# A change to a kernel

A Trainium2 kernel in raw Bass. Each change is traced through the code before it is run; then its result is given, and at the end why.

## The inputs

From the reference program:

~~~python
D_MODEL = 1024
BATCH = 1
SEQ = 256
DEPTH = 2
DEC_BATCH = 1
DEC_SEQ = 512
PAST_LEN = 128
GRID_W = 64
HEAD_DIM = 64
AXIAL_DIM = HEAD_DIM // 2
GQA_HEADS = 8
GQA_KV_HEADS = 2
GQA_GROUP = GQA_HEADS // GQA_KV_HEADS
DIFF_HEADS = 4
DIFF_V_DIM = 2 * HEAD_DIM
GQA_Q = GQA_HEADS * HEAD_DIM
GQA_KV = GQA_KV_HEADS * HEAD_DIM
DIFF_QK = DIFF_HEADS * 2 * HEAD_DIM
DIFF_V = DIFF_HEADS * DIFF_V_DIM
MIX_WIDTH = GQA_Q + DIFF_V
IN_WIDTH = GQA_Q + 2 * GQA_KV + 2 * DIFF_QK + DIFF_V
SPLITS = (GQA_Q, GQA_Q + GQA_KV, GQA_Q + 2 * GQA_KV, GQA_Q + 2 * GQA_KV + DIFF_QK, GQA_Q + 2 * GQA_KV + 2 * DIFF_QK)
D_FF = ((8 * D_MODEL + 3 * 256 - 1) // (3 * 256)) * 256
ROPE_THETA = 10000.0
Q_BLOCK = 128
NORM_EPS = 1e-6
DIFF_NORM_EPS = 1e-5
kernel_name = "hybrid_gqa_axial_diffattn_encoder"
_drawn_inputs = setup_inputs
def setup_inputs(seed: int = 0) -> dict:
    key = jax.random.key(seed)
    ks = jax.random.split(key, 18)
    f32 = jnp.float32
    def gain(k, shape):
        return 1.0 + 0.02 * jax.random.normal(k, shape, f32)
    return {
        "x_prompt": jax.random.normal(ks[0], (BATCH, SEQ, D_MODEL), f32),
        "x_sample": jax.random.normal(ks[1], (DEC_BATCH, DEC_SEQ, D_MODEL), f32),
        "w_in": jax.random.normal(ks[2], (DEPTH, D_MODEL, IN_WIDTH), f32) * D_MODEL ** -0.5,
        "w_out": jax.random.normal(ks[3], (DEPTH, MIX_WIDTH, D_MODEL), f32) * MIX_WIDTH ** -0.5,
        "attn_norm": gain(ks[4], (DEPTH, D_MODEL)),
        "gqa_q_norm": gain(ks[5], (DEPTH, HEAD_DIM)),
        "gqa_k_norm": gain(ks[6], (DEPTH, HEAD_DIM)),
        "diff_lambda_q1": 0.1 * jax.random.normal(ks[7], (DEPTH, HEAD_DIM), f32),
        "diff_lambda_k1": 0.1 * jax.random.normal(ks[8], (DEPTH, HEAD_DIM), f32),
        "diff_lambda_q2": 0.1 * jax.random.normal(ks[9], (DEPTH, HEAD_DIM), f32),
        "diff_lambda_k2": 0.1 * jax.random.normal(ks[10], (DEPTH, HEAD_DIM), f32),
        "diff_sub_norm": gain(ks[11], (DEPTH, DIFF_V_DIM)),
        "ffn_norm": gain(ks[12], (DEPTH, D_MODEL)),
        "w_gate_up": jax.random.normal(ks[13], (DEPTH, D_MODEL, 2 * D_FF), f32) * D_MODEL ** -0.5,
        "w_down": jax.random.normal(ks[14], (DEPTH, D_FF, D_MODEL), f32) * D_FF ** -0.5,
        "final_norm": gain(ks[15], (D_MODEL,)),
    }
def setup_inputs(seed=0):
    import zlib
    import numpy as np
    out = dict(_drawn_inputs(seed))
    spreads = {}
    factors = {'gqa_q_norm': 8.0,
     'gqa_k_norm': 8.0,
     'diff_lambda_q2': 4.136,
     'diff_sub_norm': 3.656,
     'ffn_norm': 3.2,
     'final_norm': 2.842}
    for name, (base, spread) in spreads.items():
        noise = np.random.default_rng([zlib.crc32(name.encode()), seed]).standard_normal(out[name].shape)
        drawn = base * np.exp(spread * noise) if base else spread * noise
        out[name] = __import__('jax').numpy.asarray(drawn.astype(out[name].dtype))
    for name, factor in factors.items():
        out[name] = (out[name] * factor).astype(out[name].dtype)
    return out
~~~

## The kernel

This version passes the check below. Parts that the changes do not touch are left out, as marked.

~~~python
import concourse.bass as bass
from concourse import mybir
from contextlib import ExitStack
F32 = mybir.dt.float32
F32R = mybir.dt.float32r
BF16 = mybir.dt.bfloat16
F16 = mybir.dt.float16
ALU = mybir.AluOpType
ACT = mybir.ActivationFunctionType
AX = mybir.AxisListType
P = 128
D = 1024
KT = D // P
T_PROMPT, T_SAMPLE = 2, 4
T = T_PROMPT + T_SAMPLE
TOK = T * P
HALF_TOK = TOK // 2
L = 2
HD = 64
GQA_Q, GQA_KV, DIFF_QK, DIFF_V = 512, 128, 512, 512
FF = 2816
FT = FF // P
EPS, SUB_EPS = 1e-6, 1e-5
PAIRS = 8
COLS = 512
PROJ = [(512, 256, 4, 2), (0, 512, 2, 8), (768, 512, 2, 8), (1280, 512, 2, 8), (1792, 512, 2, 0)]
G_KV, G_Q, G_DQ, G_DK, G_DV = range(5)
FIRST_BLOCK = [8, 0, 4, 10]
N_BLOCKS = [2, 4, 4, 4]
FF_GROUPS = [8, 8, 6]
CHUNKS_IN = sum(KT // k for _, _, k, _ in PROJ)
CHUNKS_OUT = 2 * KT // 2
FFN_BASE = [CHUNKS_IN + CHUNKS_OUT + sum(3 * f for f in FF_GROUPS[:q]) for q in range(3)]
CHUNKS = CHUNKS_IN + CHUNKS_OUT + 3 * FT
RAW = 2
SPLIT = 2
assert CHUNKS % RAW == 0
P_SCALE = 2.0 ** 14
MAP_SCALE = 2.0 ** 5
def seq_of(t):
    return (0, T_PROMPT * P, t) if t < T_PROMPT else (T_PROMPT * P, T_SAMPLE * P, t - T_PROMPT)
def build(nc, x_prompt, x_sample, w_in, w_out, gqa_q_norm, gqa_k_norm, lam_vectors, sub_gains, gains, w_gate_up, w_down, ident_c, rope_c, laminit_c, y_prompt, y_sample):
    ctx = ExitStack()
    with ctx:
        def sb(name, shape, dt=F32, where=ctx):
            return where.enter_context(nc.sbuf_tensor(name, shape, dt))
        class Signal:
            def __init__(self, name, per, credit=0):
                self.sem = ctx.enter_context(nc.semaphore(name))
                self.per, self.credit = per, credit
            def at(self, l, k):
                return l * self.per + (self.credit + 1 + k)
# ... lines 53 to 74 left out
        neg_lam = sb("neg_lam", [P, 1])
        map_scale = sb("map_scale", [P, 1])
        eps_root = sb("eps_root", [P, 1])
        sub_all = sb("sub_all", [P, L])
# ... lines 79 to 97 left out
        with ExitStack() as attn:
            qkT = sb("qkT", [P, 14, TOK], F32, attn)
            v = [sb(f"v{i}", [P, T, 640], BF16, attn) for i in range(3)]
            q_hi = sb("q_hi", [P, TOK], F32R, attn)
            q_lo = sb("q_lo", [P, TOK], F32R, attn)
            k_hi = sb("k_hi", [P, TOK], F32R, attn)
# ... lines 104 to 113 left out
        bank = ctx.enter_context(nc.psum_tensor("bank", [P, 8, 512], F32))
        BANK_T = 6
        BANK_PT, BANK_O = 4, 6
        BANK_M = 7
# ... lines 118 to 183 left out
        USED = {-2: (w_used, -1), -1: (down_done, -1)}
# ... lines 185 to 206 left out
        def spread(ap, axis, n):
            shape = list(ap.shape)
            return ap.unsqueeze(axis).broadcast_to(shape[:axis] + [n] + shape[axis:])
        def one(ap):
            return ap.rearrange("p o c -> p (o c)")
        def at(i, n=1):
            return bass.ds(i, n)
        PARTS = (slice(0, T_PROMPT * P), slice(T_PROMPT * P, TOK))
# ... lines 215 to 218 left out
        def load_x(engine, t):
            src = x_prompt[0, t * P:(t + 1) * P, :] if t < T_PROMPT else \
                x_sample[0, (t - T_PROMPT) * P:(t - T_PROMPT + 1) * P, :]
            engine.dma_start(x[:, t, :], src).then_inc(x_loaded[t].sem, 16)
        def row(ap):
            return ap.partition_broadcast(P)
# ... lines 225 to 230 left out
            def load(l, last, slot, src, k, cols):
                if last is not None:
                    sp.wait_ge(w_lo_done.sem, w_lo_done.at(l, last))
                sp.dma_start(w_raw[slot][:, :].rearrange("p (k c) -> p k c", k=k),
                             src.rearrange("l p k c -> (l p) k c")).then_inc(w_loaded[slot].sem, 16)
# ... lines 236 to 241 left out
                for c in range(2):
                    for kk in range(0, KT, 2):
                        load(l, n - RAW, n % RAW, wout[at(l), :, kk:kk + 2, c * COLS:(c + 1) * COLS], 2, COLS)
                        n += 1
                f0 = 0
                for q, F in enumerate(FF_GROUPS):
                    nb = FFN_BASE[q]
                    with sp.Fori(0, F // 2) as i:
                        for j in range(2):
                            for u in range(2):
                                m = nb + 2 * j + u
                                load(l, i * 4 + (m - RAW), m % RAW,
                                     wgu[at(l), :, :, at(i * (2 * P) + ((f0 + j) * P + u * FF), P)], KT, P)
                    for c in range(2):
                        for kk in range(0, F, 2):
                            m = nb + 2 * F + c * F // 2 + kk // 2
                            load(l, m - RAW, m % RAW, wdn[at(l), :, f0 + kk:f0 + kk + 2, c * COLS:(c + 1) * COLS], 2, COLS)
                    f0 += F
            for t in range(T):
                dst = y_prompt[0, t * P:(t + 1) * P, :] if t < T_PROMPT else \
                    y_sample[0, (t - T_PROMPT) * P:(t - T_PROMPT + 1) * P, :]
                sp.wait_ge(h_ready.sem, h_ready.at(L, t))
                sp.dma_start(dst, h_row[:, t % 3, :]).then_inc(y_stored[t % 3].sem, 16)
            for s in range(3):
                sp.wait_ge(y_stored[s].sem, 16 * T // 3)
        @block.gpsimd
        def _(pool):
            pool.dma_start(gain[:, :], row(gains[0, :])).then_inc(gain_loaded.sem, 16)
            for i, src in enumerate((gqa_q_norm, gqa_k_norm)):
                pool.dma_start(qk_gain[:, i, :, :].rearrange("p l d -> p (l d)"),
                               row(src.rearrange("l d -> (l d)"))).then_inc(const_loaded.sem, 16)
            pool.dma_start(sub_all[:, :], sub_gains).then_inc(const_loaded.sem, 16)
            pool.dma_start(rope[:, :, :, :], rope_c).then_inc(const_loaded.sem, 16)
            pool.memset(neg_half[:, :], -0.5).then_inc(half_set.sem, 1)
            pool.memset(eps_col[:, :], EPS).then_inc(half_set.sem, 1)
            def inverse_rms(l, e, sums, sums_ready, mean, mean_ready, out, out_ready, eps, used, used_event):
                if used is not None:
                    pool.wait_ge(used.sem, used.at(l, used_event))
                pool.wait_ge(sums_ready.sem, sums_ready.at(l, e))
                pool.tensor_tensor(mean, sums, eps, ALU.add).then_inc(mean_ready.sem, 1)
                pool.wait_ge(mean_ready.sem, mean_ready.at(l, e))
                pool.tensor_tensor(out, mean, neg_half[:, 0:out.shape[1]], ALU.pow).then_inc(out_ready.sem, 1)
            def norm(l, m):
                for t in range(T):
                    e = m * T + t
                    c = slice(t, t + 1)
                    inverse_rms(l, e, ss[:, c], ss_done, ms[:, c], ms_done, rstd[:, c], rstd_done, eps_col[:, 0:1],
                                None, None)
            def split_low(l, p, part, i, b):
                cols = PARTS[part]
                hi, lo = ((q_hi, q_lo), (k_hi, k_lo))[i]
                pool.wait_ge(qk_hi_done.sem, qk_hi_done.at(l, p * 4 + (2 * part + i)))
                pool.tensor_tensor(lo[:, cols], one(qkT[:, at(b), cols]), hi[:, cols].bitcast(F32),
                                   ALU.subtract).then_inc(qk_split.sem, 1)
            def head_rms(l, p, t):
                c = slice(t, t + 1)
                inverse_rms(l, (p - 4) * T + t, oss[:, c], oss_done, oms[:, c], oms_done, orstd[:, c], orstd_done,
                            eps_row[:, c], None, None)
            pool.wait_ge(half_set.sem, 2)
            with pool.Fori(0, L) as l:
                norm(l, 0)
                pool.wait_ge(h_ready.sem, h_ready.at(l, T - 1))
                pool.dma_start(gain[:, :], row(gains[at(l * 2 + 1), :].rearrange("o c -> (o c)"))).then_inc(gain_loaded.sem, 16)
                for g in range(2):
                    heads = PROJ[g][3]
                    for t in range(T):
                        e = g * T + t
                        b = t % 2
                        inverse_rms(l, e, hss[:, b, 0:heads], hss_done, hms[:, b, 0:heads], hms_done,
                                    hrstd[:, b, 0:heads], hrstd_done, eps_col[:, 0:heads],
                                    scaled if e >= 2 else None, e - 2)
                for part in range(2):
                    split_low(l, 0, part, 0, 0)
                    split_low(l, 0, part, 1, 8)
                with pool.Fori(0, 2) as kv:
                    with pool.Fori(0, 2) as r:
                        for part in range(2):
                            split_low(l, kv * 2 + r + 1, part, 0, kv * 2 + r + 1)
                            split_low(l, kv * 2 + r + 1, part, 1, kv + r + 8)
                with pool.Fori(4, 7) as p:
                    for t in range(T):
                        head_rms(l, p, t)
                        if t == 0:
                            split_low(l, p + 1, 0, 0, p + 1)
                            split_low(l, p + 1, 0, 1, p + 7)
                        if t in (1, 2):
                            split_low(l, p + 1, 1, t - 1, p + 1 + 6 * (t - 1))
                for t in range(T):
                    head_rms(l, 7, t)
                norm(l, 1)
                pool.wait_ge(h_ready.sem, h_ready.at(l, 2 * T - 1))
                pool.dma_start(gain[:, :], row(gains[at(l * 2 + 2), :].rearrange("o c -> (o c)"))).then_inc(gain_loaded.sem, 16)
            norm(L, 0)
        @block.scalar
        def _(act):
            def high(l, n0, turn, used, event):
                act.wait_ge(w_loaded[n0 % RAW].sem, (l * (CHUNKS // RAW) + (turn + 1)) * 16)
                act.wait_ge(used.sem, used.at(l, event))
                act.activation(w_hi[n0 % SPLIT][:, :], w_raw[n0 % RAW][:, :], ACT.Copy).then_inc(w_hi_done.sem, 1)
            def high_at(l, n):
                high(l, n, n // RAW, *USED[n - SPLIT])
            act.dma_start(lam_in[:, :, :, :].rearrange("p i l d -> p (i l d)"),
                          row(lam_vectors.rearrange("i l d -> (i l d)"))).then_inc(lam_loaded.sem, 16)
            for t in range(2, T):
                load_x(act, t)
            act.wait_ge(setup.sem, 2)
            act.activation(lam_exp[:, :, :], lam_sum[:, :, :], ACT.Exp).then_inc(lam_exp_done.sem, 1)
            def row_squares(l, m, t):
                act.wait_ge(x_added.sem, x_added.at(l, (-T if m == 0 else T) + t))
                act.wait_ge(x_loaded[t].sem, 16)
                if t >= 2:
                    act.wait_ge(ss_done.sem, ss_done.at(l, m * T + t - 2))
                act.activation(junk[t % 2], x[:, t, :], ACT.Square, scale=D ** -0.5,
                               accum_out=ss[:, t:t + 1]).then_inc(ss_done.sem, 1)
            def transposed_high(l, m, t):
                for b in range(2):
                    e = 2 * (m * T + t) + b
                    act.wait_ge(h_tr.sem, h_tr.at(l, e))
                    act.activation(hT_hi[:, 4 * b:4 * b + 4, t * P:(t + 1) * P],
                                   bank[:, BANK_T + b, :].rearrange("p (k q) -> p k q", q=P),
                                   ACT.Copy).then_inc(hT_hi_done.sem, 1)
            def early_squares(l, m):
                for t in range(3):
                    row_squares(l, m, t)
            def norm(l, m, chunk):
                for t in range(T):
                    transposed_high(l, m, t)
                    if t + 3 < T:
                        row_squares(l, m, t + 3)
                    if t == 1:
                        high_at(l, chunk)
            def copy_qkT(l, g, t):
                e = g * T + t
                act.wait_ge(rot_tr.sem, rot_tr.at(l, e))
                nb, b0 = N_BLOCKS[g], FIRST_BLOCK[g]
                act.activation(qkT[:, b0:b0 + nb, t * P:(t + 1) * P],
                               bank[:, BANK_T + t % 2, 0:nb * P].rearrange("p (k q) -> p k q", q=P), ACT.Copy,
                               scale=HD ** -0.5 if g in (G_Q, G_DQ) else 1.0).then_inc(qkT_done.sem, 1)
            def head_squares(l, g, t):
                e = g * T + t
                heads = PROJ[g][3]
                if e:
                    act.wait_ge(hss_done.sem, hss_done.at(l, e - 1))
                act.activation(headsq[:, 0:heads * HD], bank[:, t, 0:heads * HD],
                               ACT.Square, scale=HD ** -0.5).then_inc(headsq_done.sem, 1)
            def second_part(l, g, t):
                act.wait_ge(v_rest.sem, v_rest.at(l, t if g == G_KV else T + t))
                out, rest = (v[1][:, t, 0:P], v_rest_kv) if g == G_KV else (v[1][:, t, P:P + DIFF_V], v_rest_dv)
                act.activation(out, rest[t % 2], ACT.Copy).then_inc(v1_done.sem, 1)
            def read_projection(l, g):
                for t in range(T + 1):
                    if t < T:
                        act.wait_ge(proj_done.sem, proj_done.at(l, g * T + t))
                    if t < T and g == G_KV:
                        act.activation(v[0][:, t, 0:P], bank[:, t, P:2 * P], ACT.Copy).then_inc(v0_done.sem, 1)
                    if t < T and g == G_DV:
                        act.activation(v[0][:, t, P:P + DIFF_V], bank[:, t, :], ACT.Copy).then_inc(v0_done.sem, 1)
                    if t < T and g in (G_KV, G_Q):
                        head_squares(l, g, t)
                    if t < T and g in (G_DQ, G_DK):
                        act.activation(stage[:, t, :], bank[:, t, :], ACT.Copy).then_inc(copied.sem, 1)
                    if t and g in (G_KV, G_DV):
                        second_part(l, g, t - 1)
            def exp(l, e, t, h):
                S = seq_of(t)[1]
                b = t % 2
                act.wait_ge(max_done.sem, max_done.at(l, e * 2 + h))
                act.activation(prob[:, b, h, 0:S], bank[:, 2 * b + h, 0:S], ACT.Exp, bias=neg_max[:, b, h:h + 1],
                               accum_out=row_sum[:, t, h:h + 1]).then_inc(exp_done.sem, 1)
            def split_high(part, dst, b):
                cols = PARTS[part]
                act.activation(dst[:, cols], one(qkT[:, at(b), cols]), ACT.Copy).then_inc(qk_hi_done.sem, 1)
            def mixT_high(l, p, part, gqa):
                t0, n = (0, 2) if part == 0 else (2, 4)
                act.wait_ge(mix_tr.sem, mix_tr.at(l, p * 2 + part))
                act.activation(one(hT_hi[:, at(p), t0 * P:(t0 + n) * P]), bank[:, BANK_M, 0:n * P],
                               ACT.Copy, scale=1.0 if gqa else sub_gain[:, :]).then_inc(mixT_hi_done.sem, 1)
            def probT_high(l, e, t, h, b, scale):
                nk = seq_of(t)[1] // P
                act.wait_ge(pT_tr[h].sem, pT_tr[h].at(l, e))
                act.activation(probT[:, b, 0, 0:nk, :],
                               bank[:, BANK_PT + b, 0:nk * P].rearrange("p (k q) -> p k q", q=P), ACT.Copy,
                               scale=scale).then_inc(pT_hi[h].sem, 1)
            def gqa_pair(l, p, following):
                e0 = p * T
                for t in range(T):
                    probT_high(l, e0 + t, t, 0, 0, P_SCALE)
                    if t:
                        exp(l, e0 + (t + 1), (t + 1) % T, 1)
                    probT_high(l, e0 + t, t, 1, 1, P_SCALE)
                    exp(l, e0 + (t + 2), (t + 2) % T, 0)
                    if t == 2:
                        mixT_high(l, p, 0, True)
                    if t in (2, 4):
                        split_high(t // 2 - 1, q_hi, following[0])
                        split_high(t // 2 - 1, k_hi, following[1])
                exp(l, e0 + (T + 1), 1, 1)
                mixT_high(l, p, 1, True)
            def squares(l, p, t):
                act.wait_ge(o_done.sem, o_done.at(l, p * T + t))
                b = t % 2
                act.activation(headsq[:, b * P:(b + 1) * P], bank[:, BANK_O + b, 0:P], ACT.Square,
                               scale=1 / 8, accum_out=oss[:, t:t + 1]).then_inc(oss_done.sem, 1)
            def normed(l, p, t):
                act.wait_ge(orstd_done.sem, orstd_done.at(l, (p - 4) * T + t))
                act.activation(mix[:, t, :], bank[:, BANK_O + t % 2, 0:P], ACT.Copy,
                               scale=orstd[:, t:t + 1]).then_inc(mix_diff.sem, 1)
            def diff_pair(l, p, following):
                e0 = p * T
                for t in range(T):
                    if t >= 2:
                        squares(l, p, t - 2)
                    if following and t == 4:
                        split_high(1, k_hi, following[1])
                    act.wait_ge(exp_done.sem, exp_done.at(l, (e0 + t) * 2))
                    act.activation(eps_row[:, t:t + 1], row_sum[:, t, 0:1], ACT.Square, scale=eps_root[:, :])
                    probT_high(l, e0 + t, t, 0, t % 2, map_scale[:, :])
                    if t >= 2:
                        normed(l, p, t - 2)
                    if t + 2 < T or following:
                        for h in range(2):
                            exp(l, e0 + (t + 2), (t + 2) % T, h)
                    if following and t == 2:
                        split_high(0, q_hi, following[0])
                        split_high(0, k_hi, following[1])
                    if t == 3:
                        mixT_high(l, p, 0, False)
                        if following:
                            split_high(1, q_hi, following[0])
                squares(l, p, T - 2)
                squares(l, p, T - 1)
                normed(l, p, T - 2)
                normed(l, p, T - 1)
                mixT_high(l, p, 1, False)
            early_squares(0, 0)
            with act.Fori(0, L) as l:
                high_at(l, 0)
                norm(l, 0, 1)
                n = 0
                for g, (_, _, k, _) in enumerate(PROJ):
                    for c in range(KT // k):
                        if g == G_KV and c == 0:
                            high_at(l, 2)
                            n += 1
                            continue
                        if g and c == 2:
                            for t in range(T):
                                copy_qkT(l, g - 1, t)
                        if g == G_DV and c == 1:
                            act.wait_ge(qkT_done.sem, qkT_done.at(l, 2 * T - 1))
                            for part in range(2):
                                split_high(part, q_hi, 0)
                                split_high(part, k_hi, 8)
                        if c == KT // k - 1:
                            read_projection(l, g)
                        if n + 1 < CHUNKS_IN:
                            high_at(l, n + 2)
                        n += 1
                for t in range(2):
                    for h in range(2):
                        exp(l, t, t, h)
                high_at(l, n + 1)
                with act.Fori(0, 2) as kv:
                    with act.Fori(0, 2) as r:
                        gqa_pair(l, kv * 2 + r, (kv * 2 + r + 1, kv + r + 8))
                with act.Fori(4, 7) as p:
                    diff_pair(l, p, (p + 1, p + 7))
                diff_pair(l, 7, None)
                for _ in range(CHUNKS_OUT - 1):
                    high_at(l, n + 2)
                    n += 1
                early_squares(l, 1)
                norm(l, 1, n + 2)
                f0 = 0
                for q, F in enumerate(FF_GROUPS):
                    nb = FFN_BASE[q]
                    with act.Fori(0, F // 2) as i:
                        for j in range(2):
                            e = i * 2 + (f0 + j)
                            act.wait_ge(gate_done.sem, gate_done.at(l, e))
                            act.wait_ge(actT_lo_done.sem, actT_lo_done.at(l, e - 2))
                            act.activation(silu[:, j, :, :], bank[:, 4 * j:4 * j + 2, 0:HALF_TOK],
                                           ACT.Silu).then_inc(silu_done.sem, 1)
                            m = nb + 2 * j + 2
                            high(l, m, i * (4 // RAW) + m // RAW, gate_done, e)
                            act.wait_ge(act_ready.sem, act_ready.at(l, e))
                            act.activation(one(actT_hi[:, at(i * 2 + j), :]),
                                           silu[:, j, :, :].rearrange("p a b -> p (a b)"),
                                           ACT.Copy).then_inc(actT_hi_done.sem, 1)
                            high(l, m + 1, i * (4 // RAW) + (m + 1) // RAW, up_done, e)
                    for m in range(nb + 2 * F, nb + 3 * F):
                        if m + 2 < CHUNKS:
                            high_at(l, m + 2)
                    f0 += F
                early_squares(l + 1, 0)
            for t in range(3, T):
                row_squares(L, 0, t)
        @block.vector
        def _(dve):
            def low(l, n0, n):
                dve.wait_ge(w_hi_done.sem, w_hi_done.at(l, n))
                dve.tensor_tensor(w_lo[n0 % SPLIT][:, :], w_raw[n0 % RAW][:, :], w_hi[n0 % SPLIT][:, :].bitcast(F32),
                                  ALU.subtract).then_inc(w_lo_done.sem, 1)
            def normed_row(l, m, t, free, free_value):
                dve.wait_ge(rstd_done.sem, rstd_done.at(l, m * T + t))
                if free is not None:
                    dve.wait_ge(free.sem, free_value)
                dve.scalar_tensor_tensor(h_row[:, t % 3, :], x[:, t, :], rstd[:, t:t + 1], gain[:, :], ALU.mult,
                                         ALU.mult).then_inc(h_ready.sem, 1)
            def late_row(l, m, t):
                normed_row(l, m, t, h_tr, h_tr.at(l, 2 * (m * T + t - 3) + 1))
            def transposed_low(l, m, t):
                for b in range(2):
                    e = 2 * (m * T + t) + b
                    dve.wait_ge(hT_hi_done.sem, hT_hi_done.at(l, e))
                    dst = (slice(None), slice(4 * b, 4 * b + 4), slice(t * P, (t + 1) * P))
                    dve.tensor_tensor(hT_lo[dst], bank[:, BANK_T + b, :].rearrange("p (k q) -> p k q", q=P),
                                      hT_hi[dst].bitcast(F32), ALU.subtract).then_inc(hT_lo_done.sem, 1)
            def add_and_norm(l, done, ed, c, next_l, m):
                dve.wait_ge(gain_loaded.sem, (next_l * 2 + (m + 1)) * 16)
                for t in range(T):
                    add_to_x(l, done, ed + t, t, c)
                    if 1 <= t <= 3:
                        normed_row(next_l, m, t - 1, None, None)
                    if m and t >= 3:
                        transposed_low(next_l, m, t - 3)
            def value_place(g, t):
                if g == G_KV:
                    return slice(0, P), bank[:, t, P:2 * P], v_rest_kv[t % 2]
                return slice(P, P + DIFF_V), bank[:, t, :], v_rest_dv[t % 2]
            def value_rest(l, g, t):
                e = t if g == G_KV else T + t
                cols, src, rest = value_place(g, t)
                dve.wait_ge(v0_done.sem, v0_done.at(l, e))
                if e >= 2:
                    dve.wait_ge(v2_done.sem, v2_done.at(l, e - 2))
                dve.tensor_tensor(rest, src, v[0][:, t, cols], ALU.subtract).then_inc(v_rest.sem, 1)
            def third_part(l, g, t):
                e = t if g == G_KV else T + t
                cols, _, rest = value_place(g, t)
                dve.wait_ge(v1_done.sem, v1_done.at(l, e))
                dve.tensor_tensor(v[2][:, t, cols], rest, v[1][:, t, cols], ALU.subtract).then_inc(v2_done.sem, 1)
            def head_sums(l, g, t):
                e = g * T + t
                heads = PROJ[g][3]
                dve.wait_ge(headsq_done.sem, headsq_done.at(l, e))
                dve.tensor_reduce(hss[:, t % 2, 0:heads], headsq[:, 0:heads * HD].rearrange("p (h d) -> p h d", d=HD),
                                  AX.X, ALU.add).then_inc(hss_done.sem, 1)
            def head_scale(l, g, t):
                e = g * T + t
                heads = PROJ[g][3]
                dve.wait_ge(hrstd_done.sem, hrstd_done.at(l, e))
                if e >= T:
                    dve.wait_ge(rot_tr.sem, rot_tr.at(l, e - T))
                dve.tensor_tensor(stage[:, t, 0:heads * HD].rearrange("p (h d) -> p h d", d=HD),
                                  bank[:, t, 0:heads * HD].rearrange("p (h d) -> p h d", d=HD),
                                  spread(hrstd[:, t % 2, 0:heads], 2, HD), ALU.mult).then_inc(scaled.sem, 1)
            def read_projection(l, g):
                if g == G_DV:
                    dve.wait_ge(rot_ready.sem, rot_ready.at(l, 4 * T - 1))
                for t in range(T + 1):
                    if t < T and g in (G_KV, G_Q):
                        head_sums(l, g, t)
                    if t < T and g in (G_KV, G_DV):
                        value_rest(l, g, t)
                    if t and g in (G_KV, G_Q):
                        head_scale(l, g, t - 1)
                    if t and g in (G_KV, G_DV):
                        third_part(l, g, t - 1)
            def rotate(l, g, t):
# ... lines 612 to 614 left out
                W = heads * HD
# ... lines 616 to 630 left out
                        src.rearrange("p (h r a d) -> p h r a d", r=groups, a=2, d=half)[:, :, :, 1 - a, :],
                        spread(sin.rearrange("p (r a d) -> p r a d", r=groups, a=2)[:, :, a, :], 1, heads), ALU.mult)
                dve.tensor_tensor(xn[:, 0:W].rearrange("p (h d) -> p h d", d=HD),
                                  src.rearrange("p (h d) -> p h d", d=HD), spread(cos, 1, heads),
                                  ALU.mult).then_inc(rope_t_done.sem, 1)
                dve.wait_ge(rope_t_done.sem, rope_t_done.at(l, e))
                if g == G_KV:
                    dve.tensor_tensor(stage[:, t, 0:2 * W].rearrange("p (h r d) -> p h r d", r=2, d=HD),
                                      spread(xn[:, 0:W].rearrange("p (h d) -> p h d", d=HD), 2, 2),
                                      spread(rope_t[:, 0:W].rearrange("p (h d) -> p h d", d=HD), 2, 2),
                                      ALU.add).then_inc(rot_ready.sem, 1)
                else:
                    dve.tensor_tensor(stage[:, t, :], xn[:, :], rope_t[:, :], ALU.add).then_inc(rot_ready.sem, 1)
            def row_max(l, e, t, h):
                S = seq_of(t)[1]
                b = t % 2
                dve.wait_ge(scores_done.sem, scores_done.at(l, e * 2 + h))
                dve.tensor_reduce(neg_max[:, b, h:h + 1], bank[:, 2 * b + h, 0:S], AX.X, ALU.max,
                                  negate=True).then_inc(max_done.sem, 1)
            def inverse_sums(l, e, t):
                dve.wait_ge(exp_done.sem, exp_done.at(l, e * 2 + 1))
                dve.reciprocal(inv_sum[:, t, :], row_sum[:, t, :]).then_inc(inv_done.sem, 1)
            def combine(l, p, t):
                S = seq_of(t)[1]
                b = t % 2
                e = (p - 4) * T + t
                inverse_sums(l, p * T + t, t)
                dve.wait_ge(inv_done.sem, inv_done.at(l, p * T + t))
                dve.scalar_tensor_tensor(ratio[:, t:t + 1], row_sum[:, t, 0:1], neg_lam[:, :], inv_sum[:, t, 1:2],
                                         ALU.mult, ALU.mult).then_inc(ratio_done.sem, 1)
                dve.wait_ge(ratio_done.sem, ratio_done.at(l, e))
                dve.scalar_tensor_tensor(prob[:, b, 0, 0:S], prob[:, b, 1, 0:S], ratio[:, t:t + 1],
                                         prob[:, b, 0, 0:S], ALU.mult, ALU.add).then_inc(p_comb.sem, 1)
            def probT_low(l, e, t, h, b, scale):
                nk = seq_of(t)[1] // P
                dve.wait_ge(pT_hi[h].sem, pT_hi[h].at(l, e))
                dve.scalar_tensor_tensor(probT[:, b, 1, 0:nk, :],
                                         bank[:, BANK_PT + b, 0:nk * P].rearrange("p (k q) -> p k q", q=P), scale,
                                         probT[:, b, 0, 0:nk, :], ALU.mult, ALU.subtract).then_inc(pT_lo[h].sem, 1)
            def mixT_low(l, p, part, gqa):
                t0, n = (0, 2) if part == 0 else (2, 4)
                dve.wait_ge(mixT_hi_done.sem, mixT_hi_done.at(l, p * 2 + part))
                dst, hi = one(hT_lo[:, at(p), t0 * P:(t0 + n) * P]), one(hT_hi[:, at(p), t0 * P:(t0 + n) * P]).bitcast(F32)
                if gqa:
                    i = dve.tensor_tensor(dst, bank[:, BANK_M, 0:n * P], hi, ALU.subtract)
                else:
                    i = dve.scalar_tensor_tensor(dst, bank[:, BANK_M, 0:n * P], sub_gain[:, :], hi, ALU.mult, ALU.subtract)
                i.then_inc(mixT_lo_done.sem, 1)
            def take_product(l, e, t):
                dve.wait_ge(o_done.sem, o_done.at(l, e))
                dve.scalar_tensor_tensor(mix[:, t, :].rearrange("p (h d) -> p h d", d=HD),
                                         bank[:, BANK_O + t % 2, 0:P].rearrange("p (h d) -> p h d", d=HD),
                                         1 / P_SCALE, spread(inv_sum[:, t, :], 2, HD), ALU.mult,
                                         ALU.mult).then_inc(mix_gqa.sem, 1)
            def next_maxima(l, e):
                for h in range(2):
                    row_max(l, e, 2, h)
            def gqa_pair(l, p):
                e0 = p * T
                for t in range(T):
                    if t >= 3:
                        row_max(l, e0 + (t + 1), (t + 1) % T, 1)
                    probT_low(l, e0 + t, t, 0, 0, P_SCALE)
                    inverse_sums(l, e0 + t, t)
                    if t >= 2 and t < T - 1:
                        row_max(l, e0 + (t + 2), (t + 2) % T, 0)
                    if t:
                        take_product(l, e0 + (t - 1), t - 1)
                    probT_low(l, e0 + t, t, 1, 1, P_SCALE)
                    if t == 0:
                        for h in range(2):
                            row_max(l, e0 + 3, 3, h)
                    if t == 2:
                        mixT_low(l, p, 0, True)
                for h in range(2):
                    row_max(l, e0 + (T + 1), 1, h)
                take_product(l, e0 + (T - 1), T - 1)
                next_maxima(l, e0 + (T + 2))
                mixT_low(l, p, 1, True)
            def diff_pair(l, p, following):
                e0 = p * T
                for t in range(T):
                    if t + 1 < T:
                        combine(l, p, t + 1)
                    if t and (t + 2 < T or (following and t < T - 1)):
                        for h in range(2):
                            row_max(l, e0 + (t + 2), (t + 2) % T, h)
                    probT_low(l, e0 + t, t, 0, t % 2, map_scale[:, :])
                    if t == 3:
                        mixT_low(l, p, 0, False)
                if following:
                    for h in range(2):
                        row_max(l, e0 + (T + 1), 1, h)
                    combine(l, p + 1, 0)
                    next_maxima(l, e0 + (T + 2))
                mixT_low(l, p, 1, False)
            def layer_constants(l):
                dve.wait_ge(const_loaded.sem, 16 * 4)
                dve.tensor_copy(neg_lam[:, :], lam_dif[:, at(l)])
                dve.tensor_scalar(map_scale[:, :], lam_s[:, 1, at(l)], MAP_SCALE, None, ALU.mult)
                dve.tensor_scalar(eps_root[:, :], lam_s[:, 1, at(l)], MAP_SCALE * (2 * SUB_EPS) ** 0.5, None, ALU.mult)
                dve.tensor_tensor(sub_gain[:, :], sub_all[:, at(l)], laminit[:, 1, at(l)], ALU.mult)
                for i in range(2):
                    g = one(qk_gain[:, i, at(l), :])
                    dve.tensor_tensor(rope_g[:, 2 * i, :, :], rope[:, 2, :, :], spread(g, 1, 4), ALU.mult)
                    for a in range(2):
                        def part(ap, which):
                            return ap.rearrange("p t (r a d) -> p t r a d", r=2, a=2)[:, :, :, which, :]
                        gs = g.rearrange("p (r a d) -> p r a d", r=2, a=2)[:, :, 1 - a, :]
                        last = dve.tensor_tensor(part(rope_g[:, 2 * i + 1, :, :], a), part(rope[:, 3, :, :], a),
                                                 spread(gs, 1, 4), ALU.mult)
                last.then_inc(layer_consts.sem, 1)
                dve.wait_ge(layer_consts.sem, layer_consts.at(l, 0))
            def add_to_x(l, done, ed, t, c):
                dve.wait_ge(done.sem, done.at(l, ed))
                xs = x[:, t, c * COLS:(c + 1) * COLS]
                dve.tensor_tensor(xs, xs, bank[:, t, :], ALU.add).then_inc(x_added.sem, 1)
            dve.sem_inc(w_lo_done.sem, RAW)
            dve.sem_inc(w_used.sem, 1)
            dve.sem_inc(down_done.sem, 1)
            dve.sem_inc(mix_gqa.sem, 2)
            dve.sem_inc(mix_diff.sem, 2)
            dve.sem_inc(mixT_lo_done.sem, 1)
            dve.sem_inc(act_ready.sem, 2)
            dve.sem_inc(actT_lo_done.sem, 2)
            dve.sem_inc(x_added.sem, T)
            dve.wait_ge(lam_loaded.sem, 16)
            dve.wait_ge(laminit_loaded.sem, 16)
            pairs = lam_in[:, :, :, :].rearrange("p (s a) l d -> p s a (l d)", a=2)
            dve.tensor_tensor(lam_prod[:, :, :, :].rearrange("p s l d -> p s (l d)"), pairs[:, :, 0, :], pairs[:, :, 1, :],
                              ALU.mult).then_inc(setup.sem, 1)
            dve.wait_ge(setup.sem, 1)
            dve.tensor_reduce(lam_sum[:, :, :], lam_prod[:, :, :, :], AX.X, ALU.add).then_inc(setup.sem, 1)
            dve.wait_ge(lam_exp_done.sem, 1)
            dve.tensor_tensor(lam_dif[:, :], lam_exp[:, 1, :], lam_exp[:, 0, :], ALU.subtract).then_inc(setup.sem, 1)
            dve.wait_ge(setup.sem, 3)
            dve.tensor_tensor(lam_dif[:, :], lam_dif[:, :], laminit[:, 0, :], ALU.subtract).then_inc(setup.sem, 1)
            dve.wait_ge(setup.sem, 4)
            dve.tensor_scalar(lam_s[:, 0, :], lam_dif[:, :], -1.0, 1.0, ALU.mult, ALU.max).then_inc(setup.sem, 1)
            dve.wait_ge(setup.sem, 5)
            dve.tensor_tensor(lam_s[:, 0, :], lam_s[:, 0, :], lam_dif[:, :], ALU.max).then_inc(setup.sem, 1)
            dve.wait_ge(setup.sem, 6)
            dve.reciprocal(lam_s[:, 1, :], lam_s[:, 0, :]).then_inc(setup.sem, 1)
            dve.wait_ge(setup.sem, 7)
            dve.wait_ge(gain_loaded.sem, 16)
            for t in range(3):
                normed_row(0, 0, t, None, None)
            with dve.Fori(0, L) as l:
                low(l, 0, 0)
                transposed_low(l, 0, 0)
                late_row(l, 0, 3)
                transposed_low(l, 0, 1)
                late_row(l, 0, 4)
                low(l, 1, 1)
                transposed_low(l, 0, 2)
                late_row(l, 0, 5)
                for t in range(3, T):
                    transposed_low(l, 0, t)
                n = 0
                for g, (_, _, k, _) in enumerate(PROJ):
                    for c in range(KT // k):
                        if g == G_KV and c == 0:
                            low(l, 2, 2)
                            n += 1
                            continue
                        if g and c < 3:
                            rotate(l, g - 1, 2 * c)
                            rotate(l, g - 1, 2 * c + 1)
                        if c == KT // k - 1:
                            read_projection(l, g)
# ... lines 801 to 812 left out
                with dve.Fori(4, 7) as p:
                    diff_pair(l, p, True)
                diff_pair(l, 7, False)
                for c in range(2):
                    for kk in range(0, KT, 2):
# ... lines 818 to 866 left out
        def _(pe):
            def mm3(out, a_hi, a_lo, b_hi, b_lo, first, last):
                pe.matmul(out, a_hi, b_hi, start=first, stop=False)
                pe.matmul(out, a_hi, b_lo, start=False, stop=False)
                return pe.matmul(out, a_lo, b_hi, start=False, stop=last)
            def chunk(n0, k):
                s = n0 % SPLIT
                return (w_hi[s][:, :].rearrange("p (k c) -> p k c", k=k),
                        w_lo[s][:, :].rearrange("p (k c) -> p k c", k=k))
            def transpose_rows(l, m, t):
                e = m * T + t
                pe.wait_ge(h_ready.sem, h_ready.at(l, e))
                for b in range(2):
                    if e:
                        pe.wait_ge(hT_lo_done.sem, hT_lo_done.at(l, 2 * e + b - 2))
                    for k in range(4):
                        last = pe.transpose(bank[:, BANK_T + b, k * P:(k + 1) * P],
                                            h_row[:, t % 3, (4 * b + k) * P:(4 * b + k + 1) * P], ident[:, :])
                    last.then_inc(h_tr.sem, 1)
            def rows_product(l, t, n0, k, kt0, cols, srcT, first, last):
                hi, lo = chunk(n0, k)
                a_hi, a_lo = srcT
                for kk in range(k):
                    i = mm3(bank[:, t, 0:cols], a_hi[:, kt0 + kk, t * P:(t + 1) * P], a_lo[:, kt0 + kk, t * P:(t + 1) * P],
                            hi[:, kk, :], lo[:, kk, :], first and kk == 0, last and kk == k - 1)
                return i
            def scores(l, e, t, h, split=None, first=False):
                k0, S, _ = seq_of(t)
                b = t % 2
                if split is not None:
                    pe.wait_ge(qk_split.sem, qk_split.at(l, split * 2 + 1))
                if not first:
                    pe.wait_ge(exp_done.sem, exp_done.at(l, (e - 2) * 2 + h))
                rows = slice(h * HD, (h + 1) * HD)
                mm3(bank[:, 2 * b + h, 0:S], q_hi[rows, t * P:(t + 1) * P], q_lo[rows, t * P:(t + 1) * P],
                    k_hi[rows, k0:k0 + S], k_lo[rows, k0:k0 + S], True, True).then_inc(scores_done.sem, 1)
            def transpose_mix(l, p, part, gqa):
                t0, n = (0, 2) if part == 0 else (2, 4)
                if gqa:
                    pe.wait_ge(mix_gqa.sem, mix_gqa.at(l, p * T + (t0 + n - 1)))
                else:
                    pe.wait_ge(mix_diff.sem, mix_diff.at(l, (p - 4) * T + (t0 + n - 1)))
                for t in range(n):
                    last = pe.transpose(bank[:, BANK_M, t * P:(t + 1) * P], mix[:, t0 + t, :], ident[:, :])
                last.then_inc(mix_tr.sem, 1)
            def transpose_prob(t, h, b):
                for k in range(seq_of(t)[1] // P):
                    last = pe.transpose(bank[:, BANK_PT + b, k * P:(k + 1) * P],
                                        prob[:, t % 2, h, k * P:(k + 1) * P], ident[:, :])
                last.then_inc(pT_tr[h].sem, 1)
            def product(t, out, b, vcol, width):
                k0, S, _ = seq_of(t)
                terms = [(k, a, i) for k in range(S // P) for a, i in ((0, 0), (0, 1), (0, 2), (1, 0), (1, 1))]
                for k, a, i in terms:
                    last = pe.matmul(out, probT[:, b, a, k, :], v[i][:, k0 // P + k, at(vcol, width)],
                                     start=(k, a, i) == terms[0], stop=(k, a, i) == terms[-1])
                return last
            def gqa_transpose(l, e, t, h):
                pe.wait_ge(exp_done.sem, exp_done.at(l, e * 2 + h))
                transpose_prob(t, h, h)
            def bank_free_of_mix(l, p, t):
                if t in (1, 3):
                    pe.wait_ge(mixT_lo_done.sem, mixT_lo_done.at(l, p * 2 + (t // 2 - 1)))
            def gqa_product(l, p, t, h, vcol):
                e = p * T + t
                if h == 0:
                    pe.wait_ge(mix_gqa.sem, mix_gqa.at(l, e - 2))
                    bank_free_of_mix(l, p, t)
                pe.wait_ge(pT_lo[h].sem, pT_lo[h].at(l, e))
                last = product(t, bank[:, BANK_O + t % 2, h * HD:(h + 1) * HD], h, vcol, HD)
                if h:
                    last.then_inc(o_done.sem, 1)
# ... lines 939 to 968 left out
            def diff_transpose(l, p, t):
                pe.wait_ge(p_comb.sem, p_comb.at(l, (p - 4) * T + t))
                transpose_prob(t, 0, t % 2)
            def diff_product(l, p, t, vcol):
                e = (p - 4) * T + t
                pe.wait_ge(mix_diff.sem, mix_diff.at(l, e - 2))
                bank_free_of_mix(l, p, t)
                pe.wait_ge(pT_lo[0].sem, pT_lo[0].at(l, p * T + t))
                product(t, bank[:, BANK_O + t % 2, 0:P], t % 2, vcol, P).then_inc(o_done.sem, 1)
            def diff_pair(l, p, following, vcol):
                e0 = p * T
                pe.wait_ge(v2_done.sem, v2_done.at(l, 2 * T - 1))
                for t in range(T - 1):
                    if t and (t + 2 < T or following):
                        for h in range(2):
                            scores(l, e0 + (t + 2), (t + 2) % T, h, p * 2 + 2 if t == 4 and h == 0 else None)
                    diff_transpose(l, p, t)
                    if t:
                        diff_product(l, p, t - 1, vcol)
                    if t == 3:
                        transpose_mix(l, p, 0, False)
                diff_transpose(l, p, T - 1)
                if following:
                    scores(l, e0 + (T + 1), 1, 0)
                    scores(l, e0 + (T + 1), 1, 1)
                diff_product(l, p, T - 2, vcol)
                diff_product(l, p, T - 1, vcol)
                if following:
                    scores(l, e0 + (T + 2), 2, 0, p * 2 + 3)
                    scores(l, e0 + (T + 2), 2, 1)
                transpose_mix(l, p, 1, False)
            hT = (hT_hi, hT_lo)
            actT = (actT_hi, actT_lo)
            pe.wait_ge(ident_loaded.sem, 16)
            with pe.Fori(0, L) as l:
                def proj_product(g, t, c, n):
                    _, cols, k, _ = PROJ[g]
                    last = c == KT // k - 1
                    i = rows_product(l, t, n, k, c * k, cols, hT, c == 0, last)
                    if last:
                        i.then_inc(proj_done.sem, 1)
                    elif t == T - 1:
                        i.then_inc(w_used.sem, 1)
# ... lines 1012 to 1053 left out
                with pe.Fori(4, 7) as p:
                    diff_pair(l, p, True, p * P - 3 * P)
                diff_pair(l, 7, False, 4 * P)
                pe.wait_ge(mixT_lo_done.sem, mixT_lo_done.at(l, 2 * PAIRS - 1))
                for c in range(2):
# ... lines 1059 to 1071 left out
                def gate_up(m, done, u, j, i, halves, finish, between=None):
                    pe.wait_ge(w_lo_done.sem, w_lo_done.at(l, i * 4 + m))
                    a_hi, a_lo = chunk(m, KT)
                    for half in halves:
                        cols = slice(half * HALF_TOK, (half + 1) * HALF_TOK)
                        for k in range(KT):
                            last = mm3(bank[:, 4 * j + 2 * u + half, 0:HALF_TOK], a_hi[:, k, :], a_lo[:, k, :],
                                       hT_hi[:, k, cols], hT_lo[:, k, cols], k == 0, k == KT - 1)
                            if between and k in between:
                                transpose_rows(l, 1, between[k])
                    if finish:
                        last.then_inc(done.sem, 1)
                def ff_tile(q, i, j, f0):
                    e = i * 2 + (f0 + j)
                    if q:
                        pe.wait_ge(x_added.sem, x_added.at(l, (2 * q + 2) * T - 1))
                    pe.wait_ge(act_ready.sem, act_ready.at(l, e - 2))
                    for u, done in enumerate((gate_done, up_done)):
                        gate_up(FFN_BASE[q] + 2 * j + u, done, u, j, i, (0, 1), True)
                pe.wait_ge(hT_lo_done.sem, hT_lo_done.at(l, 2 * (T + T // 2) - 1))
                pe.wait_ge(act_ready.sem, act_ready.at(l, -2))
                gate_up(FFN_BASE[0], gate_done, 0, 0, 0, (0,), False, {3: 3, 7: 4})
                gate_up(FFN_BASE[0] + 1, up_done, 1, 0, 0, (0,), False, {3: 5})
                pe.wait_ge(hT_lo_done.sem, hT_lo_done.at(l, 4 * T - 1))
                gate_up(FFN_BASE[0], gate_done, 0, 0, 0, (1,), True)
# ... lines 1097 to 1121 left out
_INS = ["x_prompt", "x_sample", "w_in", "w_out", "gqa_q_norm", "gqa_k_norm", "lam_vectors", "sub_gains", "gains", "w_gate_up", "w_down"]
_OUTS = [(1, T_PROMPT * P, D), (1, T_SAMPLE * P, D)]
# ... lines 1124 to 1127 left out
    def angles(pos, dim):
        inv = f(10000.0) ** (-np.arange(0, dim, 2, dtype=f) / f(dim))
        ang = pos.astype(f)[:, None] * inv[None, :].astype(f)
        return np.cos(ang).astype(f), np.sin(ang).astype(f)
# ... lines 1132 to 1141 left out
def kernel(**inputs):
# ... lines 1143 to 1149 left out
    inputs["sub_gains"] = _np.asarray(inputs["diff_sub_norm"]).T
    nc = _bacc.Bacc("TRN2", target_bir_lowering=False, num_devices=1)
    arrays, args = {}, []
    for name, a in [(n, inputs[n]) for n in _INS] + list(_shape_constants().items()):
        a = _np.ascontiguousarray(a)
        arrays[f"in_{name}_dram"] = a
        args.append(nc.dram_tensor(f"in_{name}_dram", a.shape, _mybir.dt.from_np(a.dtype), kind="ExternalInput").ap())
    for i, shape in enumerate(_OUTS):
        args.append(nc.dram_tensor(f"out_{i}_dram", shape, _mybir.dt.float32, kind="ExternalOutput").ap())
# ... lines 1159 to 1162 left out
~~~

## The check

Each version is built for the chip and then run in the instruction-level simulator with its race detector on. The run must end, and the outputs must be finite and agree with the reference within bounds. A version can fail by a data race, a semaphore race, a deadlock, NaN or inf, wrong values, a read of memory that it has not written, or a refusal by the build. The simulator fills memory that was never written with NaN and refuses most reads of bytes that still belong to an earlier tile.

## Change 1, to the kernel above

~~~diff
--- before.py
+++ after.py
@@ -321,11 +321,9 @@
                 with pool.Fori(4, 7) as p:
                     for t in range(T):
                         head_rms(l, p, t)
-                        if t == 0:
-                            split_low(l, p + 1, 0, 0, p + 1)
-                            split_low(l, p + 1, 0, 1, p + 7)
                         if t in (1, 2):
-                            split_low(l, p + 1, 1, t - 1, p + 1 + 6 * (t - 1))
+                            split_low(l, p + 1, t - 1, 0, p + 1)
+                            split_low(l, p + 1, t - 1, 1, p + 7)
                 for t in range(T):
                     head_rms(l, 7, t)
                 norm(l, 1)
@@ -450,30 +448,30 @@
                 e0 = p * T
                 for t in range(T):
                     if t >= 2:
-                        squares(l, p, t - 2)
+                        normed(l, p, t - 2)
                     if following and t == 4:
                         split_high(1, k_hi, following[1])
                     act.wait_ge(exp_done.sem, exp_done.at(l, (e0 + t) * 2))
                     act.activation(eps_row[:, t:t + 1], row_sum[:, t, 0:1], ACT.Square, scale=eps_root[:, :])
                     probT_high(l, e0 + t, t, 0, t % 2, map_scale[:, :])
-                    if t >= 2:
-                        normed(l, p, t - 2)
+                    if t == T - 1:
+                        squares(l, p, t - 1)
                     if t + 2 < T or following:
                         for h in range(2):
                             exp(l, e0 + (t + 2), (t + 2) % T, h)
+                    if 1 <= t < T - 1:
+                        squares(l, p, t - 1)
+                    if t == 3:
+                        mixT_high(l, p, 0, False)
                     if following and t == 2:
                         split_high(0, q_hi, following[0])
                         split_high(0, k_hi, following[1])
-                    if t == 3:
-                        mixT_high(l, p, 0, False)
-                        if following:
-                            split_high(1, q_hi, following[0])
-                squares(l, p, T - 2)
+                    if following and t == 3:
+                        split_high(1, q_hi, following[0])
                 squares(l, p, T - 1)
                 normed(l, p, T - 2)
                 normed(l, p, T - 1)
                 mixT_high(l, p, 1, False)
-            early_squares(0, 0)
             with act.Fori(0, L) as l:
                 high_at(l, 0)
                 norm(l, 0, 1)
@@ -710,12 +708,15 @@
             def diff_pair(l, p, following):
                 e0 = p * T
                 for t in range(T):
+                    if t == 0:
+                        probT_low(l, e0, 0, 0, 0, map_scale[:, :])
                     if t + 1 < T:
                         combine(l, p, t + 1)
                     if t and (t + 2 < T or (following and t < T - 1)):
                         for h in range(2):
                             row_max(l, e0 + (t + 2), (t + 2) % T, h)
-                    probT_low(l, e0 + t, t, 0, t % 2, map_scale[:, :])
+                    if t:
+                        probT_low(l, e0 + t, t, 0, t % 2, map_scale[:, :])
                     if t == 3:
                         mixT_low(l, p, 0, False)
                 if following:
~~~

### Trace

1. The hunks in order.
 - Pool, `Fori(4, 7)`: the four `split_low` calls for pair p+1 move from t = 0 (part 0) and t = 1, 2 (part 1) to t = 1 (part 0, q and k) and t = 2 (part 1, q and k). Touches `qk_hi_done`, `qk_split`, `q_lo`, `k_lo`.
 - Scalar `diff_pair`: `normed(t-2)` moves to the head of trip t. `squares(t-1)` comes after the exps for t = 1..4 and before them for t = 5. At t = 3 `mixT_high` precedes the q split. Touches banks 6 and 7, `headsq`, `oss`, `mix`, `oss_done`, `mix_diff`.
 - Scalar, before `act.Fori(0, L)`: `early_squares(0, 0)` is removed. Touches `ss[:, 0:3]`, `junk`, `ss_done`.
 - Vector `diff_pair`: `probT_low` of t = 0 goes ahead of `combine(l, p, 1)`. Touches `probT`, `pT_lo[0]`, `p_comb`.

2. Pool splits. `split_low` waits `qk_hi_done.at(l, p * 4 + (2 * part + i))`. For p = 4 the calls name pair 5: events 20, 21 at t = 1 and 22, 23 at t = 2. ScalarE produces q0, k0 at t = 2 (20, 21), q1 at t = 3 (22), and k1 at the head of t = 4 (23). The order matches. The columns agree too: old `split_low(l, p + 1, 1, t - 1, p + 1 + 6 * (t - 1))` gave block 5 for q and 11 for k, and the new calls use p+1 = 5 and p+7 = 11.

3. Can Pool block ScalarE here? At t = 1 Pool finishes `head_rms(1)`, then waits for q0 and k0. These come after `squares(1)` in ScalarE's trip 2 and need nothing later from Pool. At t = 2 Pool finishes `head_rms(2)` first and then waits for k1. ScalarE's trip 4 starts with `normed(2)`, which needs `orstd_done` of token 2, already issued ahead of that wait. No cycle appears; trips p = 5 and 6 have the same offsets.

4. Scalar `squares` at the earlier place. It waits `o_done.at(l, p * T + t)`. In trip t = 1, `squares(0)` needs `diff_product(0)`, which PE issues in its own trip 1 after scores(3) and `diff_transpose(1)`. Those scores wait for exp of token 1, already done, and the transpose waits for `combine(1)`. In ScalarE's trip 1, exp of token 3 precedes `squares(0)` and needs scores(3), issued earlier on PE. Both are reachable.

5. Middle trip, t = 3. `normed(1)` goes first and needs `orstd_done` 1, from `squares(1)` in trip 2. `squares(2)` needs `diff_product(2)`, whose `mix_diff.at(l, e - 2)` asks for token 0, normed in trip 2. Then `mixT_high` part 0 needs `transpose_mix`, which waits for `mix_diff` of token 1, already issued. That transpose overwrites bank 7, where token 1's product lay; both of its readers on ScalarE precede that `mix_diff` increment in queue order, and ScalarE is strict FIFO. The overwrite is ordered.

6. Last trip, t = 5. `normed(3)` frees bank 7 for token 5's product. `squares(4)` precedes exp of token 7 (next pair's token 1). PE issues `diff_transpose(5)`, both score tiles of T + 1, then `diff_product(4)`. The score tiles wait for exps of the current token 5, which ScalarE ran in its trip 3. Nothing needs the exp behind `squares(4)`. For p = 7 there is no following pair and the chain is shorter. `eps_row` of each token is still written before its `oss_done` increment.

7. Vector hunk. Does `probT_low(0)` ahead of `combine(1)` starve PE? It waits `pT_hi[0]`, which needs PE's `diff_transpose(0)`, which waits only for `p_comb` of token 0. For following pairs, `combine(l, p + 1, 0)` at the end of the previous pair gives it. For p = 4 its producer is in lines left out, but that step is not altered. The hunk itself adds no circular need.

8. The removed call. Who now writes `ss[:, 0:3]` for layer 0? The only writer is `row_squares`, with `.then_inc(ss_done.sem, 1)`. Its calls are in `early_squares`, in `norm`, and in the final loop after the layers. Inside the loop, `norm(l, 0, 1)` calls `row_squares(l, m, t + 3)` only under `if t + 3 < T`, hence rows 3, 4, 5. `early_squares(l, 1)` and `early_squares(l + 1, 0)` come later in the body; the latter serves layer 1 at the earliest. So rows 0 to 2 of layer 0 have no producer ahead of the loop.

9. Does any unit wait for them? Pool enters `norm(0, 0)` and for t = 0 runs `pool.wait_ge(sums_ready.sem, sums_ready.at(l, e))` on `ss_done`, event 0, the first increment: value 1 if the credit is 0. The Signal declarations are partly left out, but the `dve.sem_inc` list that supplies starting credits does not contain `ss_done`. The row 3 wait `ss_done.at(l, m * T + t - 2)` also treats event 0 as row 0's.

10. Can ScalarE reach any other increment of `ss_done`? It runs `high_at(0, 0)`: chunk 0 is loaded and `w_used` got its credit of 1, so it passes. Next, in `norm`, `transposed_high(0, 0, 0)` stands before `row_squares(l, m, 3)` and waits `h_tr`. `h_tr` is incremented by PE's `transpose_rows`, which first waits `h_ready`. VectorE increments `h_ready` in `normed_row(0, 0, 0, None, None)`, before its layer loop, after waiting `rstd_done`. `rstd_done` comes from Pool after `ms_done`, which follows the `ss_done` wait of step 9.

11. The ring is closed: ScalarE waits for `h_tr`, PE for `h_ready`, VectorE for `rstd_done`, Pool for `ss_done`, and the only increments are on ScalarE behind its wait. The Trainium skill states that ScalarE, VectorE and GpSimd queues are strict FIFO, so `row_squares` of row 3 cannot overtake. SP can load one chunk and then waits on `w_lo_done`, which VectorE never advances past its credit.

12. Could something fail before that? Up to the stall only loads, memsets, the lambda set-up, and one weight copy run, all unchanged. No changed operand has a new shape, memory or engine, so no build refusal for an operand is visible. A read of unwritten `ss` is not reached, as its wait never passes.

13. Weighing: the reordered attention code holds together on the printed lines but is never reached. The missing prologue stalls every schedule at the first row of layer 0. The forecast is a deadlock.

Verdict before the run: it deadlocks (chance of passing: 2 in 100).

### Result

The version deadlocked.

~~~text
DeadlockException: Deadlock detected!
simulate(): machine quiescent with 27 timeline(s) still parked — deadlock:
  core 0 I-1110: parked on SemWait { wait: SyncWait { sync_type: semaphore, id: 124, ant_name: Some("h_tr"), wait_mode: sem_ge_reg, wait_value: None, wait_reg: Some("Activation_tmp_1107") }, receive_overhead_ns: 8 }
  core 0 I-2723: parked on SemWait { wait: SyncWait { sync_type: semaphore, id: 122, ant_name: Some("rstd_done"), wait_mode: sem_ge_imm, wait_value: Some(1), wait_reg: None }, receive_overhead_ns: 7 }
  core 0 I-4468: parked on SemWait { wait: SyncWait { sync_type: semaphore, id: 123, ant_name: Some("h_ready"), wait_mode: sem_ge_reg, wait_value: None, wait_reg: Some("PE_tmp_4465") }, receive_overhead_ns: 29 }
[cut]
~~~

## Trying a fix

Steps 8 to 11 found it. The message shows ScalarE parked on `h_tr` (`Activation_tmp_1107`), I-2723 on `rstd_done` for 1, and PE on `h_ready` (`PE_tmp_4465`); the rest is cut. A repair must supply squares of rows 0 to 2 before the layer loop.

~~~diff
--- before.py
+++ after.py
@@ -473,4 +473,5 @@
                 normed(l, p, T - 1)
                 mixT_high(l, p, 1, False)
+            early_squares(0, 0)
             with act.Fori(0, L) as l:
                 high_at(l, 0)
~~~

ScalarE again makes the first three `ss_done` increments before it waits for `h_tr`, so Pool, VectorE and PE can move on, and layer 0 regains the counts of layer 1. The reordered attention code is reached for the first time. Its printed lines keep each product's squares ahead of its `normed`, the split order and the `probT` reuse behind `o_done`. The left-out lines are unchanged, so a hidden second fault seems unlikely. Chance of passing: 93 in 100.

The patched version passed the check.

The patched version passed, so the restored call supplies the missing sums and counts; it was not run on a chip. The patch cures the fault by taking back one line of the change, the removal of `early_squares(0, 0)`, and keeps the reordering in Pool, ScalarE and VectorE. The pass covers these hunks together, so none is proven alone. The forecast's remark on a hidden second fault rests partly on left-out lines. Its demand that the squares come "before the layer loop" is stricter than the deadlock requires: it is enough that they come before ScalarE's first wait for `h_tr`, which stands inside the loop body.

## Why change 1 failed

The rule comes from the code: a wait needs an increment that does not stand behind it in the ring.

Before the change, `early_squares(0, 0)` stood in front of `act.Fori(0, L)`. ScalarE made the sums and the `ss_done` increments of rows 0 to 2 of layer 0 before its first wait for `h_tr`. For layer 1 the call `early_squares(l + 1, 0)` at the end of the body does the same.

A chip would hang too: the Trainium skill's page on debugging hangs lists an unsatisfiable set of semaphore waits as a cause. Not run there.

The trace in hindsight. Steps 8 to 11 decided it: no producer for rows 0 to 2, then the closed ring.

One side claim is too narrow. Step 12 says "only loads, memsets, the lambda set-up, and one weight copy run", yet nine `dve.sem_inc` credits run as well, among them the `w_used` credit that step 10 uses. The finding is untouched.

Step 9 left the `ss_done` credit open because its declaration is not printed; the parked `rstd_done` wait fits a credit of 0. Step 11's account of SP rests partly on left-out load calls, and step 7 left the first `combine` of p = 4 open. The patched version keeps the attention reordering of steps 2 to 7, so the simulator accepts it; on the chip it is not run.

To carry over. When a call ahead of a software-pipelined loop is removed, list the rows and semaphore increments it supplied, and check that the first trip can obtain each without passing a wait that depends on it.
